# A change to a kernel

A Trainium2 kernel in Tile. Each change is traced through the code before it is run; then its result is given, and at the end why.

## The inputs

From the reference program:

~~~python
D_MODEL = 1024
BATCH = 1
SEQ = 512
DEPTH = 1
HEAD_DIM = 64
ROPE_DIM = HEAD_DIM // 4
ROPE_THETA = 500000.0
DIFF_HEADS = 4
DIFF_V_DIM = 2 * HEAD_DIM
NSA_HEADS = 8
NSA_KV_HEADS = 2
NSA_GROUP = NSA_HEADS // NSA_KV_HEADS
N_BRANCH = 3
CMP_BLOCK = 32
CMP_STRIDE = 16
CMP_HIDDEN = 4 * HEAD_DIM
SEL_BLOCK = 64
SEL_TOP_N = 16
WINDOW = 512
D_FF = 2816
Q_BLOCK = 128
SEL_Q_CHUNK = 64
MIX_WIDTH = DIFF_HEADS * DIFF_V_DIM + NSA_HEADS * HEAD_DIM
IN_SIZES = (DIFF_HEADS * 2 * HEAD_DIM, DIFF_HEADS * 2 * HEAD_DIM, DIFF_HEADS * DIFF_V_DIM,
            NSA_HEADS * HEAD_DIM) + (NSA_KV_HEADS * HEAD_DIM,) * 6 + (NSA_HEADS * N_BRANCH,)
IN_WIDTH = sum(IN_SIZES)
EPS = 1e-6
NEG_INF = -1e30
FORCE_SCORE = 1e9
kernel_name = "hymba_diffattn_nsa_macaron_layer"
_drawn_inputs = setup_inputs
def setup_inputs(seed: int = 0) -> dict:
    key = jax.random.key(seed)
    ks = jax.random.split(key, 26)
    f32 = jnp.float32
    L = DEPTH
    def w(k, shape, fan_in):
        return jax.random.normal(k, shape, f32) * fan_in ** -0.5
    def gain(k, n):
        return 1.0 + 0.1 * jax.random.normal(k, (L, n), f32)
    return {
        'x': jax.random.normal(ks[0], (BATCH, SEQ, D_MODEL), f32),
        'ff1_norm_pre': gain(ks[1], D_MODEL),
        'ff1_w_gate': w(ks[2], (L, D_MODEL, D_FF), D_MODEL),
        'ff1_w_up': w(ks[3], (L, D_MODEL, D_FF), D_MODEL),
        'ff1_w_down': w(ks[4], (L, D_FF, D_MODEL), D_FF),
        'ff1_norm_post': gain(ks[5], D_MODEL),
        'mix_norm_pre': gain(ks[6], D_MODEL),
        'w_in': w(ks[7], (L, D_MODEL, IN_WIDTH), D_MODEL),
        'lambda_q1': 0.1 * jax.random.normal(ks[8], (L, HEAD_DIM), f32),
        'lambda_k1': 0.1 * jax.random.normal(ks[9], (L, HEAD_DIM), f32),
        'lambda_q2': 0.1 * jax.random.normal(ks[10], (L, HEAD_DIM), f32),
        'lambda_k2': 0.1 * jax.random.normal(ks[11], (L, HEAD_DIM), f32),
        'diff_subln': gain(ks[12], DIFF_V_DIM),
        'cmp_pe_k': 0.1 * jax.random.normal(ks[13], (L, CMP_BLOCK, HEAD_DIM), f32),
        'cmp_k_w1': w(ks[14], (L, CMP_BLOCK * HEAD_DIM, CMP_HIDDEN), CMP_BLOCK * HEAD_DIM),
        'cmp_k_w2': w(ks[15], (L, CMP_HIDDEN, HEAD_DIM), CMP_HIDDEN),
        'cmp_pe_v': 0.1 * jax.random.normal(ks[16], (L, CMP_BLOCK, HEAD_DIM), f32),
        'cmp_v_w1': w(ks[17], (L, CMP_BLOCK * HEAD_DIM, CMP_HIDDEN), CMP_BLOCK * HEAD_DIM),
        'cmp_v_w2': w(ks[18], (L, CMP_HIDDEN, HEAD_DIM), CMP_HIDDEN),
        'w_out': w(ks[19], (L, MIX_WIDTH, D_MODEL), MIX_WIDTH),
        'mix_norm_post': gain(ks[20], D_MODEL),
        'ff2_norm_pre': gain(ks[21], D_MODEL),
        'ff2_w_gate': w(ks[22], (L, D_MODEL, D_FF), D_MODEL),
        'ff2_w_up': w(ks[23], (L, D_MODEL, D_FF), D_MODEL),
        'ff2_w_down': w(ks[24], (L, D_FF, D_MODEL), D_FF),
        'ff2_norm_post': gain(ks[25], D_MODEL),
    }
def setup_inputs(seed=0):
    import zlib
    import numpy as np
    out = dict(_drawn_inputs(seed))
    spreads = {}
    factors = {'lambda_k1': 8.0, 'lambda_q2': 8.0, 'cmp_pe_k': 8.0}
    for name, (base, spread) in spreads.items():
        noise = np.random.default_rng([zlib.crc32(name.encode()), seed]).standard_normal(out[name].shape)
        drawn = base * np.exp(spread * noise) if base else spread * noise
        out[name] = jnp.asarray(drawn.astype(out[name].dtype))
    for name, factor in factors.items():
        out[name] = (out[name] * factor).astype(out[name].dtype)
    return out
~~~

## The kernel

This version passes the check below.

~~~python
import math
from contextlib import ExitStack
import concourse.bass as bass
import concourse.tile as tile
from concourse import mybir
from concourse.masks import make_identity
from concourse._compat import with_exitstack
F32 = mybir.dt.float32
F32R = mybir.dt.float32r
BF16 = mybir.dt.bfloat16
AF = mybir.ActivationFunctionType
ALU = mybir.AluOpType
AX = mybir.AxisListType
P = 128
D = 1024
S = 512
KT = D // P
NT = S // P
DFF = 2816
NF = DFF // P
WIN = 2840
DH = 64
NH = 8
NG = 2
HG = 4
DIFF_H = 4
NCB = 31
CHID = 256
EPS = 1e-6
NEG = -1e30
LAMBDA_INIT = 0.8 - 0.6 * math.exp(0.0)
TAIL = 4
HEAD = 2
RING = 6
class Stream:
    def __init__(self, nc, raw, ring, ahead):
        self.nc, self.raw, self.ring, self.ahead = nc, raw, ring, ahead
        self.specs, self.made, self.taken = [], [], 0
    def add(self, src, a, b, eng=None):
        self.specs.append((src, a, b, eng or self.nc.vector))
    def _make(self):
        nc = self.nc
        i = len(self.made)
        src, a, b, eng = self.specs[i]
        n = a * b
        raw = self.raw.tile([P, 1024], F32, name=f"raw{i}", tag="raw", bufs=4)
        rv = raw[:, :n].rearrange("p (a b) -> p a b", a=a)
        nc.sync.dma_start(rv, src)
        t = self.ring.tile([P, 2, 1024], F32R, name=f"wp{i}", tag="ring", bufs=RING)
        nc.scalar.copy(t[:, 0, :n], raw[:, :n])
        eng.tensor_sub(t[:, 1, :n], raw[:, :n], t.bitcast(F32)[:, 0, :n])
        self.made.append(tuple(t[:, j, :n].rearrange("p (a b) -> p a b", a=a) for j in range(2)))
    def prefetch(self, n):
        while len(self.made) < min(len(self.specs), n):
            self._make()
    def next(self):
        self.prefetch(self.taken + self.ahead)
        w = self.made[self.taken]
        self.made[self.taken] = None
        self.taken += 1
        return w
@with_exitstack
def layer(ctx: ExitStack, tc: tile.TileContext, io, out):
    nc = tc.nc
    cst = ctx.enter_context(tc.tile_pool(name="cst", bufs=1))
    sb = ctx.enter_context(tc.tile_pool(name="sb", bufs=1))
    ident = cst.tile([P, P], F32, name="ident")
    make_identity(nc, ident)
    identb = cst.tile([P, P], BF16, name="identb")
    nc.vector.tensor_copy(identb, ident)
    mhalf = cst.tile([P, 4], F32, name="mhalf")
    nc.vector.memset(mhalf, -0.5)
    def slot8(name, dtype=F32R):
        return sb.tile([P, 4, 512], dtype, name=name, tag="A", bufs=11)
    def slot4(name, shape, dtype=F32):
        return sb.tile(shape, dtype, name=name, tag="M", bufs=5)
    def slot2(name, shape, dtype=F32):
        return sb.tile(shape, dtype, name=name, tag="S", bufs=14)
    def small(name, shape, dtype=F32):
        return sb.tile(shape, dtype, name=name, tag="sm", bufs=24)
    x_res = []
    def gain(name, factor):
        g = slot4(name + "_g", [P, D])
        nc.sync.dma_start(g, bass.AP(tensor=io[name].tensor, offset=io[name].offset, ap=[[0, P], [1, D]]))
        nc.vector.tensor_scalar(g, g, factor, None, op0=ALU.mult)
        return g
    ws = Stream(nc, sb, sb, RING - 1)
    def add_ffn(f):
        for c in range(NF):
            for w in ("gate", "up"):
                ws.add(io[f"{f}_w_{w}"][0, :, c * P:(c + 1) * P].rearrange("(k p) f -> p k f", p=P), KT, P)
        for c in range(NF):
            ws.add(io[f"{f}_w_down"][0, c * P:(c + 1) * P, :].rearrange("p (a b) -> p a b", a=2), 2, 512)
    def add_in(c0, n):
        for j in range(4):
            ws.add(io["w_in"][0, 256 * j:256 * (j + 1), c0:c0 + n].rearrange("(k p) f -> p k f", p=P), 2, n,
                   nc.gpsimd)
    add_ffn("ff1")
    add_in(2048, 512)
    add_in(2560, 280)
    for w in "kv":
        for j in range(4):
            ws.add(io[f"cmp_{w}_w1"][0, 512 * j:512 * (j + 1), :].rearrange("(k p) f -> p k f", p=P), 4, CHID,
                   nc.gpsimd)
    for c0 in (1536, 512, 1024, 0):
        add_in(c0, 512)
    for k in (4, 5, 6, 7, 0, 1, 2, 3):
        ws.add(io["w_out"][0, k * P:(k + 1) * P, :].rearrange("p (a b) -> p a b", a=2), 2, 512, nc.gpsimd)
    add_ffn("ff2")
    def rstd(ss, n, second=None):
        w = ss.shape[-1]
        ms = small("ms", [P, w])
        nc.vector.tensor_scalar(ms, ss, second if second is not None else 0.0, n * EPS, op0=ALU.add, op1=ALU.add)
        r = small("r", [P, w])
        nc.gpsimd.tensor_tensor(r, ms, mhalf[:, :w], op=ALU.pow)
        return r
    def split(hi, lo, src):
        nc.scalar.copy(hi, src)
        nc.vector.tensor_sub(lo, src, hi.bitcast(F32))
    def new_xT(name):
        return [[slot8(f"{name}{p}{j}") for j in range(2)] for p in "hl"]
    def prenorm(t, g, xT, bank):
        x = x_res[t]
        junk = slot2("junk", [P, D], BF16)
        ss = small("ss", [P, 1])
        nc.scalar.activation(junk, x, AF.Square, accum_out=ss)
        r = rstd(ss, D)
        xn = slot4("xn", [P, D])
        nc.vector.scalar_tensor_tensor(xn, x, r, g, op0=ALU.mult, op1=ALU.mult)
        def transposes():
            for j in range(2):
                ps = bank(f"xt{j}")
                for k in range(4):
                    nc.tensor.transpose(ps[:, k * P:(k + 1) * P], xn[:, (4 * j + k) * P:(4 * j + k + 1) * P], ident)
                sl = slice(t * P, (t + 1) * P)
                split(xT[0][j][:, :, sl], xT[1][j][:, :, sl], ps.rearrange("p (k q) -> p k q", k=4))
        return transposes
    def postnorm(t, y, g):
        x = x_res[t]
        ss = small("ss2", [P, 2])
        for j in range(2):
            junk = slot2("junk", [P, 512], BF16)
            nc.scalar.activation(junk, y[j], AF.Square, accum_out=ss[:, j:j + 1])
        r = rstd(ss[:, 0:1], D, ss[:, 1:2])
        for j in range(2):
            sl = slice(j * 512, (j + 1) * 512)
            tmp = slot2("tmp", [P, 512])
            nc.vector.scalar_tensor_tensor(tmp, y[j], r, g[:, sl], op0=ALU.mult, op1=ALU.mult)
            nc.vector.tensor_add(x[:, sl], x[:, sl], tmp)
    def mm3(ps, a, b, start, stop):
        nc.tensor.matmul(ps, a[0], b[0], start=start, stop=False)
        nc.tensor.matmul(ps, a[0], b[1], start=False, stop=False)
        nc.tensor.matmul(ps, a[1], b[0], start=False, stop=stop)
    def ffn(f, xT, bank, between, after):
        h = [slot8(f"{f}h{j}", F32) for j in range((NF + 3) // 4)]
        def hv(c):
            return h[c // 4][:, c % 4, :]
        def chunk(c, wg, wu, t0, t1):
            n = t1 - t0
            ps = []
            for w in (wg, wu):
                p = bank("gu")[:, :n]
                for k in range(KT):
                    mm3(p, (w[0][:, k, :], w[1][:, k, :]),
                        tuple(xT[s][k // 4][:, k % 4, t0:t1] for s in range(2)), k == 0, k == KT - 1)
                ps.append(p)
            sg = slot2("sg", [P, 512])
            nc.scalar.activation(sg[:, :n], ps[0], AF.Silu)
            nc.vector.tensor_mul(hv(c)[:, t0:t1], sg[:, :n], ps[1])
        w = [(ws.next(), ws.next()) for _ in range(HEAD)]
        for j in range(2):
            between(j)
            for c in range(HEAD):
                chunk(c, *w[c], j * S // 2, (j + 1) * S // 2)
        for c in range(HEAD, NF):
            chunk(c, ws.next(), ws.next(), 0, S)
        y = [[bank("y") for _ in range(2)] for _ in range(NT)]
        def split_h(c):
            hh, hl = slot2("hh", [P, S], F32R), slot2("hl", [P, S], F32R)
            split(hh, hl, hv(c))
            return hh, hl
        def down(c, t, a, w):
            sl = slice(t * P, (t + 1) * P)
            for s, r in ((0, 0), (0, 1), (1, 0)):
                for j in range(2):
                    nc.tensor.matmul(y[t][j], a[s][:, sl], w[r][:, j, :], start=c == 0 and s + r == 0,
                                     stop=c == NF - 1 and s == 1)
        for c in range(NF - TAIL):
            a, w = split_h(c), ws.next()
            for t in range(NT):
                down(c, t, a, w)
        aw = [(split_h(c), ws.next()) for c in range(NF - TAIL, NF)]
        for t in range(NT):
            for c in range(TAIL):
                down(NF - TAIL + c, t, *aw[c])
            after(t, y[t])
    for t in range(NT):
        x = sb.tile([P, D], F32, name=f"x{t}", tag="x", bufs=4)
        nc.sync.dma_start(x, io["x"][0, t * P:(t + 1) * P, :])
        x_res.append(x)
        if t == 0:
            g1 = gain("ff1_norm_pre", math.sqrt(D))
            ws.prefetch(2)
    trig = cst.tile([P, NT, 4, 8], F32, name="trig")
    cmask = cst.tile([P, NT, 33], F32, name="cmask")
    dmask = cst.tile([P, P], F32, name="dmask")
    with tc.tile_pool(name="ps1", bufs=1, space=bass.MemoryType.PSUM, reuse_waits="tile") as ps1:
        def bank1(name):
            return ps1.tile([P, 512], F32, name=name, tag="b", bufs=8)
        xT = new_xT("xa")
        todo = [prenorm(t, g1, xT, bank1) for t in range(NT)]
        def between(j):
            for f in todo[2 * j:2 * j + 2]:
                f()
        xTm = []
        turn = []
        def after1(t, y):
            if t == 0:
                xTm.append(new_xT("xb"))
                after1.g = (gain("ff1_norm_post", 0.5 * math.sqrt(D)), gain("mix_norm_pre", math.sqrt(D)))
            postnorm(t, y, after1.g[0])
            turn.append(prenorm(t, after1.g[1], xTm[0], lambda n: bt(n)))
            if t in (2, 3):
                turn.pop(0)()
        psm = []
        def bp(name):
            return bank1(name) if not psm else psm[0].tile([P, 512], F32, name=name, tag="p", bufs=2)
        def bs(name):
            return psm[0].tile([P, 512], F32, name=name, tag="s", bufs=3)
        def bt(name):
            return bank1(name) if not psm else psm[0].tile([P, 512], F32, name=name, tag="t", bufs=2)
        def by(name):
            return bs(name)
        def bv(name):
            return psm[0].tile([P, 512], F32, name=name, tag="v", bufs=1)
        ffn("ff1", xT, bank1, between, after1)
        xT = xTm[0]
    nc.sync.dma_start(trig, io["trig"].rearrange("(t p) a b -> p t a b", p=P))
    nc.sync.dma_start(cmask, io["cmask"].rearrange("(t p) c -> p t c", p=P))
    nc.sync.dma_start(dmask, io["dmask"])
    mp = ExitStack()
    psm.append(mp.enter_context(tc.tile_pool(name="psm", bufs=1, space=bass.MemoryType.PSUM, reuse_waits="tile")))
    dmb = cst.tile([P, P], BF16, name="dmb")
    nc.vector.tensor_copy(dmb, dmask)
    cmb = cst.tile([P, NT, HG, 32], BF16, name="cmb")
    nc.vector.tensor_copy(cmb, cmask[:, :, None, :32].to_broadcast([P, NT, HG, 32]))
    lamt = slot2("lamt", [P, 4, DH])
    for j, n in enumerate(("lambda_q1", "lambda_k1", "lambda_q2", "lambda_k2")):
        nc.sync.dma_start(lamt[:, j, :], bass.AP(tensor=io[n].tensor, offset=io[n].offset, ap=[[0, P], [1, DH]]))
    lp = slot2("lp", [P, 2, DH])
    nc.vector.tensor_mul(lp, lamt[:, 0::2, :], lamt[:, 1::2, :])
    ls = cst.tile([P, 2], F32, name="ls")
    nc.vector.tensor_reduce(ls, lp, axis=AX.X, op=ALU.add)
    le = cst.tile([P, 2], F32, name="le")
    nc.scalar.activation(le, ls, AF.Exp)
    nlam = cst.tile([P, 1], F32, name="nlam")
    nc.vector.tensor_sub(nlam, le[:, 1:2], le[:, 0:1])
    nc.vector.tensor_scalar(nlam, nlam, 1.0, -LAMBDA_INIT, op0=ALU.mult, op1=ALU.add)
    gsub = cst.tile([P, 2 * DH], F32, name="gsub")
    nc.sync.dma_start(gsub, bass.AP(tensor=io["diff_subln"].tensor, offset=io["diff_subln"].offset,
                                    ap=[[0, P], [1, 2 * DH]]))
    nc.vector.tensor_scalar(gsub, gsub, math.sqrt(2 * DH) * (1.0 - LAMBDA_INIT), None, op0=ALU.mult)
    def project_k(ps, t, w, n, j):
        for k in (2 * j, 2 * j + 1):
            sl = slice(t * P, (t + 1) * P)
            mm3(ps[:, :n], tuple(xT[s][k // 4][:, k % 4, sl] for s in range(2)),
                tuple(w[j][s][:, k % 2, :] for s in range(2)), k == 0, k == KT - 1)
    def project(t, w, n):
        ps = bp("pr")
        for j in range(4):
            project_k(ps, t, w, n, j)
        return ps
    def rope(dst, src, t, n, o):
        r = dst.shape[2]
        xr = src.rearrange("p (n d) -> p n d", d=DH)[:, :, :16].rearrange("p n (a b) -> p n a b", a=2)
        cs = slot2("cs", [P, 2, n, 2, 8])
        for j in range(2):
            nc.vector.tensor_mul(cs[:, j], xr, trig[:, t, o + j, None, None, :].to_broadcast([P, n, 2, 8]))
        def half(j, a):
            return cs[:, j, :, a, None, :].to_broadcast([P, n, r, 8])
        nc.vector.tensor_sub(dst[:, :, :, 0:8], half(0, 0), half(1, 1))
        nc.vector.tensor_add(dst[:, :, :, 8:16], half(0, 1), half(1, 0))
    def transposed(dup, j0, n):
        ps = bt("tp")
        for j in range(n):
            nc.tensor.transpose(ps[:, j * P:(j + 1) * P], dup[:, j0 + j].rearrange("p a b -> p (a b)"), ident)
        return ps[:, :n * P].rearrange("p (n q) -> p n q", n=n)
    def stacked(dst, ps):
        nc.scalar.copy(dst, ps)
        nc.vector.tensor_sub(dst[DH:], ps[DH:], dst.bitcast(F32)[DH:])
    kT = [slot4(f"kT{b}", [P, NG, S], F32R) for b in range(2)]
    vN = [[slot2(f"v{b}{p}", [P, NT, P], F32R) for p in "hl"] for b in range(2)]
    kc2 = slot4("kc2", [P, 4, 256])
    gates = cst.tile([P, NT, NH, 3], F32, name="gates")
    def keys(b, t, src):
        dup = slot2("kdup", [P, NG, 2, DH])
        nc.scalar.copy(dup, src.rearrange("p (n d) -> p n d", d=DH)[:, :, None, :].to_broadcast([P, NG, 2, DH]))
        rope(dup, src, t, NG, 0)
        return lambda: stacked(kT[b][:, :, t * P:(t + 1) * P], transposed(dup, 0, NG))
    def group_a(t, w):
        ps = project(t, w, 512)
        cd = slot2("cdup", [P, 4, 2, DH])
        nc.scalar.copy(cd, ps[:, :256].rearrange("p (n d) -> p n d", d=DH)[:, :, None, :].to_broadcast([P, 4, 2, DH]))
        kt = keys(0, t, ps[:, 256:384])
        split(vN[0][0][:, t, :], vN[0][1][:, t, :], ps[:, 384:512])
        def rest():
            pc = transposed(cd, 0, 4)
            us = slice(t * DH, (t + 1) * DH)
            nc.scalar.copy(kc2[:DH, :, us], pc[:DH, :, 0::2])
            nc.vector.tensor_copy(kc2[DH:, :, us], pc[DH:, :, 1::2])
            kt()
        return rest
    def group_b(t, w):
        ps = project(t, w, 280)
        kt = keys(1, t, ps[:, 0:128])
        split(vN[1][0][:, t, :], vN[1][1][:, t, :], ps[:, 128:256])
        gt = gates[:, t].rearrange("p h b -> p (h b)")
        nc.scalar.activation(gt, ps[:, 256:280], AF.Exp, scale=-1.0)
        nc.vector.tensor_scalar(gt, gt, 1.0, 1.0, op0=ALU.mult, op1=ALU.add)
        nc.vector.reciprocal(gt, gt)
        nc.vector.tensor_scalar(gates[:, t, :, 0], gates[:, t, :, 0], cmask[:, t, 32:33], None, op0=ALU.mult)
        return kt
    M = NG * NCB
    kcT = cst.tile([P, NG, 32], F32R, name="kcT")
    nc.vector.memset(kcT.bitcast(F32), 0.0)
    vc = [cst.tile([32, NG, DH], F32R, name=f"vc{p}") for p in "hl"]
    def windows(i, n):
        pe = cst.tile([P, 16], F32, name=f"pe{n}")
        a = io[f"cmp_pe_{n}"]
        nc.sync.dma_start(pe, bass.AP(tensor=a.tensor, offset=a.offset, ap=[[1, P], [P, 16]]))
        X = slot8(f"X{n}", F32R).rearrange("p a b -> p (a b)").rearrange("p (s r) -> p s r", s=2)
        xr = slot4(f"xr{n}", [P, 16, NG, NCB])
        for g in range(NG):
            base = kc2[:, 2 * i + g, :]
            win = bass.AP(tensor=base.tensor, offset=base.offset, ap=[base.ap[0], [1, 16], [8, NCB]])
            nc.vector.tensor_add(xr[:, :, g, :], win, pe[:, :, None].to_broadcast([P, 16, NCB]))
        split(X[:, 0, :16 * M], X[:, 1, :16 * M], xr.rearrange("p j g c -> p (j g c)"))
        return X
    def hidden(X):
        ps = bp("cm")
        for j in range(4):
            w = ws.next()
            for q in range(4):
                k = 4 * j + q
                mm3(ps[:M, :CHID], tuple(X[:, s, k * M:(k + 1) * M] for s in range(2)),
                    tuple(w[s][:, q, :] for s in range(2)), k == 0, k == 15)
        pre = slot2("pre", [M, CHID])
        nc.scalar.copy(pre, ps[:M, :CHID])
        u = slot2("gu", [M, CHID])
        nc.vector.tensor_mul(u, pre, pre)
        nc.vector.tensor_scalar(u, u, 0.044715, 1.0, op0=ALU.mult, op1=ALU.add)
        nc.vector.tensor_mul(u, u, pre)
        nc.scalar.activation(u, u, AF.Tanh, scale=math.sqrt(2.0 / math.pi))
        nc.vector.scalar_tensor_tensor(u, u, 1.0, pre, op0=ALU.add, op1=ALU.mult)
        return u
    def compressed(n, u):
        w2r = slot2("w2r", [P, 2, DH])
        nc.sync.dma_start(w2r, io[f"cmp_{n}_w2"][0].rearrange("(k p) d -> p k d", p=P))
        dup = 2 if n == "k" else 1
        w2 = [slot2("w2", [P, 2, dup, DH], F32R) for p in "hl"]
        split(w2[0], w2[1], w2r[:, :, None, :].to_broadcast([P, 2, dup, DH]))
        pt = bt("ht")
        for k in range(2):
            nc.tensor.transpose(pt[:, k * DH:k * DH + M], u[:, k * P:(k + 1) * P], ident[:M, :M])
        hT = [slot2(f"hT{p}", [P, 2, M], F32R) for p in "hl"]
        pv = pt[:, :2 * DH].rearrange("p (k m) -> p k m", k=2)[:, :, :M]
        nc.scalar.activation(hT[0], pv, AF.Copy, scale=0.5)
        nc.vector.scalar_tensor_tensor(hT[1], pv, 0.5, hT[0].bitcast(F32), op0=ALU.mult, op1=ALU.subtract)
        def rest():
            ps = bt("c2")
            if n == "k":
                for k in range(2):
                    mm3(ps[:, :M], tuple(w2[s][:, k].rearrange("p a d -> p (a d)") for s in range(2)),
                        tuple(hT[s][:, k, :] for s in range(2)), k == 0, k == 1)
                stacked(kcT[:, :, :NCB], ps[:, :M].rearrange("p (g c) -> p g c", g=NG))
            else:
                for g in range(NG):
                    for k in range(2):
                        mm3(ps[:NCB, g * DH:(g + 1) * DH],
                            tuple(hT[s][:, k, g * NCB:(g + 1) * NCB] for s in range(2)),
                            tuple(w2[s][:, k, 0, :] for s in range(2)), k == 0, k == 1)
                split(vc[0][:NCB], vc[1][:NCB], ps[:NCB, :P].rearrange("p (g d) -> p g d", g=NG))
        return rest
    qT, qd, dk, dv = {}, {}, [], []
    def doubled(src, t, scaled):
        dup = slot4("qdup", [P, NH, 2, DH])
        nc.scalar.activation(dup, src.rearrange("p (n d) -> p n d", d=DH)[:, :, None, :].to_broadcast([P, NH, 2, DH]),
                             AF.Copy, scale=0.125 if scaled else 1.0)
        rope(dup, src, t, NH, 2 if scaled else 0)
        return dup
    def queries_T(key):
        q = slot8("qT").rearrange("p a b -> p (a b)").rearrange("p (s h q) -> p s h q", s=2, h=NH)
        for j in range(2):
            split(q[:, 0, 4 * j:4 * j + 4, :], q[:, 1, 4 * j:4 * j + 4, :], transposed(qd[key], 4 * j, 4))
        qT[key] = q
    def scores(q, h, k, i):
        L = (i + 1) * P
        ps = bs("sc")
        nc.tensor.matmul(ps[:, :L], q[:, 0, h, :], k[:, :L], start=True, stop=False)
        nc.tensor.matmul(ps[:, :L], q[:, 1, h, :], k[:, :L], start=False, stop=False)
        nc.tensor.matmul(ps[:, L - P:L], identb, dmb, start=False, stop=True)
        return ps[:, :L]
    def exps(ps, i, total):
        L = (i + 1) * P
        nm = small("nm", [P, 1])
        nc.vector.tensor_reduce(nm, ps, axis=AX.X, op=ALU.max, negate=True)
        p = slot2("p", [P, S])
        nc.scalar.activation(p[:, :L], ps, AF.Exp, bias=nm, accum_out=total)
        return p
    oN = slot8("oN", F32)
    accs = {}
    def nsa_compressed(i, g):
        st = {}
        def s():
            q, gt = qT["n", i], gates[:, i, g * HG:(g + 1) * HG, :]
            sc = bs("sc")[:, :HG * 32].rearrange("p (h c) -> p h c", h=HG)
            for h in range(HG):
                for e in range(2):
                    nc.tensor.matmul(sc[:, h, :], q[:, e, g * HG + h, :], kcT[:, g, :], start=h + e == 0, stop=False)
            nc.tensor.matmul(sc, identb, cmb[:, i], start=False, stop=True)
            mx = small("mx", [P, HG])
            nc.vector.tensor_reduce(mx, sc, axis=AX.X, op=ALU.max)
            pc = st["p"] = slot2("pc", [P, HG, 32])
            nc.vector.tensor_sub(pc, sc, mx[:, :, None].to_broadcast([P, HG, 32]))
            nc.scalar.activation(pc, pc, AF.Exp)
            l = small("l", [P, HG])
            nc.vector.tensor_reduce(l, pc, axis=AX.X, op=ALU.add)
            cf = small("cf", [P, HG])
            nc.vector.reciprocal(cf, l)
            nc.vector.tensor_mul(cf, cf, gt[:, :, 0])
            nc.vector.tensor_mul(pc, pc, cf[:, :, None].to_broadcast([P, HG, 32]))
        def t():
            pt = bt("ct")[:32]
            for h in range(HG):
                nc.tensor.transpose(pt[:, h * P:(h + 1) * P], st["p"][:, h, :], ident)
            st["t"] = slot2("ch", [32, S], F32R), slot2("cl", [32, S], F32R)
            split(*st["t"], pt)
        def v():
            acc = accs[i, g] = bv("acc")
            mm3(acc[:DH], tuple(vc[e][:NCB, g, :] for e in range(2)), tuple(x[:NCB] for x in st["t"]), True, False)
        return [(0.9, s)], [(0.5, t), (0.65, v)]
    def nsa_full(i, g, b):
        st = {"p": []}
        L = (i + 1) * P
        def s(h):
            if h == 0:
                st["l"] = small("l", [P, HG])
            sc = scores(qT["n", i], g * HG + h, kT[b][:, g, :], i)
            st["p"].append(exps(sc, i, st["l"][:, h:h + 1]))
            if h == HG - 1:
                cf = small("cf", [P, HG])
                nc.vector.reciprocal(cf, st["l"])
                nc.vector.tensor_mul(cf, cf, gates[:, i, g * HG:(g + 1) * HG, 1 + b])
                for p, j in zip(st["p"], range(HG)):
                    nc.vector.tensor_scalar(p[:, :L], p[:, :L], cf[:, j:j + 1], None, op0=ALU.mult)
        def t(kb):
            pt = bt("pt")
            for h in range(HG):
                nc.tensor.transpose(pt[:, h * P:(h + 1) * P], st["p"][h][:, kb * P:(kb + 1) * P], ident)
            st["t", kb] = slot2("th", [P, S], F32R), slot2("tl", [P, S], F32R)
            split(*st["t", kb], pt)
        def v(kb):
            acc = accs[i, g]
            mm3(acc[:DH], tuple(vN[b][e][:, kb, g * DH:(g + 1) * DH] for e in range(2)), st["t", kb],
                False, b == 1 and kb == i)
            if b == 1 and kb == i:
                qs = slice(i * P, (i + 1) * P)
                av = acc[:DH].rearrange("p (a e q) -> p a e q", a=2, e=2)
                nc.scalar.copy(oN[:DH, 2 * g:2 * g + 2, qs], av[:, :, 0, :])
                nc.vector.tensor_copy(oN[DH:, 2 * g:2 * g + 2, qs], av[:, :, 1, :])
        first = [(0.06 + 0.107 * (i + 1), lambda h=h: s(h)) for h in range(HG)]
        second = [(0.45, lambda: t(0))]
        for kb in range(1, i + 1):
            second += [(0.45, lambda kb=kb: t(kb)), (0.65, lambda kb=kb: v(kb - 1))]
        return first, second + [(0.65, lambda: v(i))]
    oT = []
    od = {}
    def diff(i, h):
        st = {"p": []}
        L = (i + 1) * P
        def s(m):
            if m == 0:
                st["l"] = small("l", [P, 2])
                if h == 0:
                    od[i] = slot2("o", [P, DIFF_H, P])
            j = 2 * h + m
            sc = scores(qT["d", i], j, dk[j // 4][:, j % 4, :], i)
            st["p"].append(exps(sc, i, st["l"][:, m:m + 1]))
            if m == 1:
                p = st["p"]
                r = small("cf", [P, 2])
                nc.vector.reciprocal(r, st["l"])
                nc.vector.tensor_mul(r[:, 1:2], r[:, 1:2], nlam)
                nc.vector.tensor_scalar(p[0][:, :L], p[0][:, :L], r[:, 0:1], None, op0=ALU.mult)
                nc.vector.scalar_tensor_tensor(p[0][:, :L], p[1][:, :L], r[:, 1:2], p[0][:, :L],
                                               op0=ALU.mult, op1=ALU.add)
        def t():
            pt = bt("pt")
            for kb in range(i + 1):
                nc.tensor.transpose(pt[:, kb * P:(kb + 1) * P], st["p"][0][:, kb * P:(kb + 1) * P], ident)
            st["t"] = slot2("th", [P, S], F32R), slot2("tl", [P, S], F32R)
            split(st["t"][0][:, :L], st["t"][1][:, :L], pt[:, :L])
        def v():
            if h % 2 == 0:
                accs["d", i] = bv("acc").rearrange("p (h d) -> p h d", h=4)
            acc = accs["d", i][:, h % 2, :]
            th, tl = st["t"]
            vs = slice(h * P, (h + 1) * P)
            for kb in range(i + 1):
                ks = slice(kb * P, (kb + 1) * P)
                nc.tensor.matmul(acc, th[:, ks], dv[0][:, kb, vs], start=h % 2 == 0 and kb == 0, stop=False)
                nc.tensor.matmul(acc, th[:, ks], dv[1][:, kb, vs], start=False, stop=False)
                nc.tensor.matmul(acc, tl[:, ks], dv[0][:, kb, vs], start=False, stop=h % 2 == 1 and kb == i)
            if h % 2 == 1:
                nc.scalar.copy(od[i][:, h - 1:h + 1, :], accs["d", i][:, :2, :])
        first = [(0.06 + 0.107 * (i + 1), lambda m=m: s(m)) for m in range(2)]
        return first, [(0.11 * (i + 1), t), (0.32 * (i + 1), v)]
    def diff_norm(i):
        o = od[i]
        sq = slot2("sq", [P, DIFF_H, P])
        nc.scalar.activation(sq, o, AF.Square)
        ss = small("ss4", [P, DIFF_H])
        nc.vector.tensor_reduce(ss, sq, axis=AX.X, op=ALU.add)
        r = rstd(ss, 2 * DH)
        for h in range(DIFF_H):
            nc.vector.scalar_tensor_tensor(o[:, h, :], o[:, h, :], r[:, h:h + 1], gsub, op0=ALU.mult, op1=ALU.mult)
    def diff_T(i):
        if len(oT[0]) == 1:
            for s in range(2):
                oT[s].append(slot8(f"oD{s}"))
        pt = bt("ot")
        for h in range(DIFF_H):
            nc.tensor.transpose(pt[:, h * P:(h + 1) * P], od[i][:, h, :], ident)
        sl = slice(i * P, (i + 1) * P)
        split(oT[0][1][:, :, sl], oT[1][1][:, :, sl], pt.rearrange("p (h q) -> p h q", h=4))
    yn = []
    def out_proj(t, k0, w, done):
        sl = slice(t * P, (t + 1) * P)
        y = []
        def step(k):
            if not y:
                y.extend(bp("y") for _ in range(2))
            if not w[k]:
                w[k].append(ws.next())
            for s, r in ((0, 0), (0, 1), (1, 0)):
                for j in range(2):
                    nc.tensor.matmul(y[j], oT[s][k0][:, k, sl], w[k][0][r][:, j, :],
                                     start=k + s + r == 0, stop=k == 3 and s == 1)
            if k == 3:
                done(t, y)
        return [(1.3, lambda k=k: step(k)) for k in range(4)]
    def part(t, j):
        return yn[t // 2][:, 2 * (t % 2) + j, :]
    def keep(t, y):
        if t == 0:
            yn.extend(slot8(f"yn{j}", F32) for j in range(2))
        for j in range(2):
            nc.scalar.copy(part(t, j), y[j])
    xTf = []
    def after_mix(t, y):
        if t == 0:
            after_mix.g = (gain("mix_norm_post", math.sqrt(D)), gain("ff2_norm_pre", math.sqrt(D)))
            xTf.append(new_xT("xc"))
        for j in range(2):
            nc.vector.tensor_add(part(t, j), part(t, j), y[j])
        y = [part(t, j) for j in range(2)]
        postnorm(t, y, after_mix.g[0])
        turn.append(prenorm(t, after_mix.g[1], xTf[0], lambda n: bt(n)))
    def projection(get, t, n, then):
        st = {}
        def step(k):
            if k == 0:
                st["ps"] = bp("pr")
            project_k(st["ps"], t, get(), n, k)
            if k == 3:
                then(st["ps"])
        return [(1.3, lambda k=k: step(k)) for k in range(4)]
    def group(n, then):
        w = []
        def get():
            if not w:
                w.extend(ws.next() for _ in range(4))
            return w
        steps, late = [], None
        for t in range(NT):
            box = []
            p = projection(get, t, n, lambda ps, t=t, box=box: box.append(then(t, ps)))
            if late is not None:
                p.insert(2, late)
            steps += p
            late = (0.9, lambda box=box: box[0] and box[0]())
        return steps, late
    def weave(main, fill):
        tm, tf = sum(c for c, _ in main), sum(c for c, _ in fill)
        dm = df = 0.0
        fill = list(fill)
        for c, f in main:
            f()
            dm += c
            while fill and df * tm < dm * tf:
                df += fill[0][0]
                fill.pop(0)[1]()
        for _, f in fill:
            f()
    def merge(a, b):
        r = []
        ta, tb = sum(c for c, _ in a) or 1, sum(c for c, _ in b) or 1
        ia = ib = 0
        ca = cb = 0.0
        while ia < len(a) or ib < len(b):
            if ib >= len(b) or (ia < len(a) and ca / ta <= cb / tb):
                ca += a[ia][0]
                r.append(a[ia])
                ia += 1
            else:
                cb += b[ib][0]
                r.append(b[ib])
                ib += 1
        return r
    def run(steps):
        for _, f in steps:
            f()
    w = [ws.next() for _ in range(4)]
    late = []
    for t in range(NT):
        late.append(group_a(t, w))
        if t < 2:
            turn.pop(0)()
        if t:
            late.pop(0)()
    wb = [ws.next() for _ in range(4)]
    lb = [group_b(0, wb)]
    late.pop(0)()
    X = [windows(0, "k"), windows(1, "v")]
    for t in range(1, NT):
        lb.append(group_b(t, wb))
        lb.pop(0)()
    uk = hidden(X[0])
    lb.pop(0)()
    uv = hidden(X[1])
    ck = compressed("k", uk)
    def then_q(t, ps):
        qd["n", t] = doubled(ps, t, True)
    def then_dk(t, ps):
        if t == 0:
            dk.extend(slot8(f"dk{j}") for j in range(2))
        dup = doubled(ps, t, False)
        def rest():
            for j in range(2):
                stacked(dk[j][:, :, t * P:(t + 1) * P], transposed(dup, 4 * j, 4))
        return rest
    def then_dv(t, ps):
        if t == 0:
            dv.extend(slot8(f"dv{p}") for p in "hl")
        split(dv[0][:, t, :], dv[1][:, t, :], ps)
    dqn = []
    def then_dq(t, ps):
        if t == 0:
            dqn.append(slot8("dqn", F32))
        v = dqn[0][:, t, :].rearrange("p (n r d) -> p n r d", n=NH, r=1)
        nc.scalar.mul(v[:, :, 0, :], ps.rearrange("p (n d) -> p n d", d=DH), 0.125)
        rope(v, ps, t, NH, 2)
    def diff_dup(t):
        dup = slot4("qdup", [P, NH, 2, DH])
        v = dqn[0][:, t, :].rearrange("p (n d) -> p n d", d=DH)
        nc.scalar.copy(dup, v[:, :, None, :].to_broadcast([P, NH, 2, DH]))
        qd["d", t] = dup
    gq, _ = group(512, then_q)
    per = len(gq) // NT
    nq_steps = [gq[0:4], gq[4:9], gq[9:14], gq[14:19]]
    run(nq_steps[0])
    cv = compressed("v", uv)
    ck()
    run(nq_steps[1])
    cv()
    queries_T(("n", 0))
    fill = nq_steps[2] + nq_steps[3]
    for then in (then_dk, then_dv, then_dq):
        steps, tail = group(512, then)
        fill += steps + [tail]
    main, second = [], []
    for i in range(NT):
        units = [u for g in range(NG) for u in (nsa_compressed(i, g), nsa_full(i, g, 0), nsa_full(i, g, 1))]
        for n, (a, b) in enumerate(units):
            main += merge(a, second)
            second = b
            if n == len(units) - 2 and i + 1 < NT:
                main.append((0.9, lambda i=i: queries_T(("n", i + 1))))
    main += second
    weave(main, fill)
    diff_dup(0)
    queries_T(("d", 0))
    oT.extend([slot8(f"oN{s}")] for s in range(2))
    for j in range(4):
        split(oT[0][0][:, j], oT[1][0][:, j], oN[:, j])
    wn, wd = [[] for _ in range(4)], [[] for _ in range(4)]
    stages, second = [], []
    for i in range(NT):
        main = []
        for h in range(DIFF_H):
            a, b = diff(i, h)
            main += merge(a, second)
            second = b
            if h == 0:
                if i:
                    main.append((0, lambda i=i: diff_norm(i - 1)))
                if i + 1 < NT:
                    main.append((0, lambda i=i: diff_dup(i + 1)))
            if h == 2 and i + 1 < NT:
                main.append((0.9, lambda i=i: queries_T(("d", i + 1))))
        stages.append(main)
    weave(stages[0] + stages[1], [x for t in range(NT) for x in out_proj(t, 0, wn, keep)])
    diff_T(0)
    weave(stages[2], out_proj(0, 1, wd, after_mix))
    diff_T(1)
    third = out_proj(1, 1, wd, after_mix)
    weave(stages[3], third[:2] + [(0.9, lambda: turn.pop(0)())] + third[2:])
    diff_T(2)
    run(second)
    third = out_proj(2, 1, wd, after_mix)
    run(third[:2])
    turn.pop(0)()
    run(third[2:])
    diff_norm(3)
    turn.pop(0)()
    diff_T(3)
    run(out_proj(3, 1, wd, after_mix))
    mp.close()
    with tc.tile_pool(name="ps2", bufs=1, space=bass.MemoryType.PSUM, reuse_waits="tile") as ps2:
        def bank2(name):
            return ps2.tile([P, 512], F32, name=name, tag="b", bufs=8)
        def after2(t, y):
            if t == 0:
                after2.g = gain("ff2_norm_post", 0.5 * math.sqrt(D))
            postnorm(t, y, after2.g)
            nc.sync.dma_start(out[0, t * P:(t + 1) * P, :], x_res[t])
        def between2(j):
            if j:
                turn.pop(0)()
        def bt(name):
            return bank2(name)
        ffn("ff2", xTf[0], bank2, between2, after2)
_INS = ["x", "ff1_norm_pre", "ff1_w_gate", "ff1_w_up", "ff1_w_down", "ff1_norm_post", "mix_norm_pre", "w_in",
        "lambda_q1", "lambda_k1", "lambda_q2", "lambda_k2", "diff_subln", "cmp_pe_k", "cmp_k_w1", "cmp_k_w2",
        "cmp_pe_v", "cmp_v_w1", "cmp_v_w2", "w_out", "mix_norm_post", "ff2_norm_pre", "ff2_w_gate", "ff2_w_up",
        "ff2_w_down", "ff2_norm_post"]
def _constants(np):
    f = np.float32
    inv = f(500000.0) ** (-np.arange(0, 16, 2, dtype=f) / f(16))
    ang = np.arange(S, dtype=f)[:, None] * inv[None, :]
    cos, sin = np.cos(ang), np.sin(ang)
    trig = np.stack([cos, sin, cos * f(0.125), sin * f(0.125)], axis=1).astype(f)
    t = np.arange(S)[:, None]
    c = np.arange(32)[None, :]
    valid = (16 * c + 31 <= t) & (c < NCB)
    cmask = np.concatenate([np.where(valid, f(0), f(NEG)), (t >= 31).astype(f)], axis=1).astype(f)
    i = np.arange(P)
    dmask = np.where(i[None, :] <= i[:, None], f(0), f(NEG)).astype(f)
    return {"trig": trig, "cmask": cmask, "dmask": dmask}
def kernel(**inputs):
    import numpy as np
    import concourse.bacc as bacc
    from concourse.bass_utils import run_bass_kernel_spmd
    nc = bacc.Bacc("TRN2", target_bir_lowering=False, num_devices=1, dynamic_dma_scratch_size=1024)
    arrays = {n: np.ascontiguousarray(inputs[n]) for n in _INS}
    arrays.update(_constants(np))
    io = {n: nc.dram_tensor(n, a.shape, F32, kind="ExternalInput").ap() for n, a in arrays.items()}
    out = nc.dram_tensor("out", (1, S, D), F32, kind="ExternalOutput").ap()
    with tile.TileContext(nc) as tc:
        layer(tc, io, out)
    r = run_bass_kernel_spmd(nc, [arrays], core_ids=[0])
    return r.results[0]["out"]
~~~

## The check

Each version is built for the chip and then run in the instruction-level simulator with its race detector on. The run must end, and the outputs must be finite and agree with the reference within bounds. A version can fail by a data race, a semaphore race, a deadlock, NaN or inf, wrong values, a read of memory that it has not written, or a refusal by the build. The simulator fills memory that was never written with NaN and refuses most reads of bytes that still belong to an earlier tile. Tile gives a tile its slot at its first write; tiles of one tag take their slots in the order in which the code first writes them, while other ready work may be reordered; a deadlock over slots is found when the kernel is built.

## Change 1, to the kernel above

~~~diff
--- before.py
+++ after.py
@@ -91,21 +91,22 @@
                 ws.add(io[f"{f}_w_{w}"][0, :, c * P:(c + 1) * P].rearrange("(k p) f -> p k f", p=P), KT, P)
         for c in range(NF):
             ws.add(io[f"{f}_w_down"][0, c * P:(c + 1) * P, :].rearrange("p (a b) -> p a b", a=2), 2, 512)
-    def add_in(c0, n):
+    def add_in(c0, n, engs):
         for j in range(4):
             ws.add(io["w_in"][0, 256 * j:256 * (j + 1), c0:c0 + n].rearrange("(k p) f -> p k f", p=P), 2, n,
-                   nc.gpsimd)
+                   engs[j % len(engs)])
     add_ffn("ff1")
-    add_in(2048, 512)
-    add_in(2560, 280)
+    both = (nc.vector, nc.gpsimd)
+    add_in(2048, 512, both)
+    add_in(2560, 280, both)
     for w in "kv":
         for j in range(4):
             ws.add(io[f"cmp_{w}_w1"][0, 512 * j:512 * (j + 1), :].rearrange("(k p) f -> p k f", p=P), 4, CHID,
-                   nc.gpsimd)
+                   both[j % 2])
     for c0 in (1536, 512, 1024, 0):
-        add_in(c0, 512)
+        add_in(c0, 512, (nc.gpsimd,))
     for k in (4, 5, 6, 7, 0, 1, 2, 3):
-        ws.add(io["w_out"][0, k * P:(k + 1) * P, :].rearrange("p (a b) -> p a b", a=2), 2, 512, nc.gpsimd)
+        ws.add(io["w_out"][0, k * P:(k + 1) * P, :].rearrange("p (a b) -> p a b", a=2), 2, 512, both[k % 2])
     add_ffn("ff2")
     def rstd(ss, n, second=None):
         w = ss.shape[-1]
@@ -151,7 +152,7 @@
         nc.tensor.matmul(ps, a[0], b[0], start=start, stop=False)
         nc.tensor.matmul(ps, a[0], b[1], start=False, stop=False)
         nc.tensor.matmul(ps, a[1], b[0], start=False, stop=stop)
-    def ffn(f, xT, bank, between, after):
+    def ffn(f, xT, bank, between, after, halves=(0, 1)):
         h = [slot8(f"{f}h{j}", F32) for j in range((NF + 3) // 4)]
         def hv(c):
             return h[c // 4][:, c % 4, :]
@@ -168,8 +169,8 @@
             nc.scalar.activation(sg[:, :n], ps[0], AF.Silu)
             nc.vector.tensor_mul(hv(c)[:, t0:t1], sg[:, :n], ps[1])
         w = [(ws.next(), ws.next()) for _ in range(HEAD)]
-        for j in range(2):
-            between(j)
+        for n, j in enumerate(halves):
+            between(n)
             for c in range(HEAD):
                 chunk(c, *w[c], j * S // 2, (j + 1) * S // 2)
         for c in range(HEAD, NF):
@@ -488,12 +489,11 @@
             st["p"].append(exps(sc, i, st["l"][:, m:m + 1]))
             if m == 1:
                 p = st["p"]
-                r = small("cf", [P, 2])
+                r = st["r"] = small("cf", [P, 2])
                 nc.vector.reciprocal(r, st["l"])
-                nc.vector.tensor_mul(r[:, 1:2], r[:, 1:2], nlam)
-                nc.vector.tensor_scalar(p[0][:, :L], p[0][:, :L], r[:, 0:1], None, op0=ALU.mult)
-                nc.vector.scalar_tensor_tensor(p[0][:, :L], p[1][:, :L], r[:, 1:2], p[0][:, :L],
-                                               op0=ALU.mult, op1=ALU.add)
+                c = small("c", [P, 1])
+                nc.vector.scalar_tensor_tensor(c, r[:, 1:2], nlam, st["l"][:, 0:1], op0=ALU.mult, op1=ALU.mult)
+                nc.vector.scalar_tensor_tensor(p[0][:, :L], p[1][:, :L], c, p[0][:, :L], op0=ALU.mult, op1=ALU.add)
         def t():
             pt = bt("pt")
             for kb in range(i + 1):
@@ -501,18 +501,15 @@
             st["t"] = slot2("th", [P, S], F32R), slot2("tl", [P, S], F32R)
             split(st["t"][0][:, :L], st["t"][1][:, :L], pt[:, :L])
         def v():
-            if h % 2 == 0:
-                accs["d", i] = bv("acc").rearrange("p (h d) -> p h d", h=4)
-            acc = accs["d", i][:, h % 2, :]
+            acc = bv("acc")[:, :P]
             th, tl = st["t"]
             vs = slice(h * P, (h + 1) * P)
             for kb in range(i + 1):
                 ks = slice(kb * P, (kb + 1) * P)
-                nc.tensor.matmul(acc, th[:, ks], dv[0][:, kb, vs], start=h % 2 == 0 and kb == 0, stop=False)
+                nc.tensor.matmul(acc, th[:, ks], dv[0][:, kb, vs], start=kb == 0, stop=False)
                 nc.tensor.matmul(acc, th[:, ks], dv[1][:, kb, vs], start=False, stop=False)
-                nc.tensor.matmul(acc, tl[:, ks], dv[0][:, kb, vs], start=False, stop=h % 2 == 1 and kb == i)
-            if h % 2 == 1:
-                nc.scalar.copy(od[i][:, h - 1:h + 1, :], accs["d", i][:, :2, :])
+                nc.tensor.matmul(acc, tl[:, ks], dv[0][:, kb, vs], start=False, stop=kb == i)
+            nc.scalar.activation(od[i][:, h, :], acc, AF.Copy, scale=st["r"][:, 0:1])
         first = [(0.06 + 0.107 * (i + 1), lambda m=m: s(m)) for m in range(2)]
         return first, [(0.11 * (i + 1), t), (0.32 * (i + 1), v)]
     def diff_norm(i):
@@ -552,13 +549,13 @@
     def part(t, j):
         return yn[t // 2][:, 2 * (t % 2) + j, :]
     def keep(t, y):
-        if t == 0:
+        if not yn:
             yn.extend(slot8(f"yn{j}", F32) for j in range(2))
         for j in range(2):
             nc.scalar.copy(part(t, j), y[j])
     xTf = []
     def after_mix(t, y):
-        if t == 0:
+        if not xTf:
             after_mix.g = (gain("mix_norm_post", math.sqrt(D)), gain("ff2_norm_pre", math.sqrt(D)))
             xTf.append(new_xT("xc"))
         for j in range(2):
@@ -575,14 +572,14 @@
             if k == 3:
                 then(st["ps"])
         return [(1.3, lambda k=k: step(k)) for k in range(4)]
-    def group(n, then):
+    def group(n, then, order=range(NT)):
         w = []
         def get():
             if not w:
                 w.extend(ws.next() for _ in range(4))
             return w
         steps, late = [], None
-        for t in range(NT):
+        for t in order:
             box = []
             p = projection(get, t, n, lambda ps, t=t, box=box: box.append(then(t, ps)))
             if late is not None:
@@ -590,18 +587,18 @@
             steps += p
             late = (0.9, lambda box=box: box[0] and box[0]())
         return steps, late
-    def weave(main, fill):
-        tm, tf = sum(c for c, _ in main), sum(c for c, _ in fill)
+    def weave(main, fill, ready=None):
+        tm, tf = sum(x[0] for x in main), sum(x[0] for x in fill)
         dm = df = 0.0
         fill = list(fill)
-        for c, f in main:
-            f()
-            dm += c
-            while fill and df * tm < dm * tf:
+        for x in main:
+            x[1]()
+            dm += x[0]
+            while fill and df * tm < dm * tf and (ready is None or fill[0][2] in ready):
                 df += fill[0][0]
                 fill.pop(0)[1]()
-        for _, f in fill:
-            f()
+        for x in fill:
+            x[1]()
     def merge(a, b):
         r = []
         ta, tb = sum(c for c, _ in a) or 1, sum(c for c, _ in b) or 1
@@ -655,7 +652,7 @@
         split(dv[0][:, t, :], dv[1][:, t, :], ps)
     dqn = []
     def then_dq(t, ps):
-        if t == 0:
+        if not dqn:
             dqn.append(slot8("dqn", F32))
         v = dqn[0][:, t, :].rearrange("p (n r d) -> p n r d", n=NH, r=1)
         nc.scalar.mul(v[:, :, 0, :], ps.rearrange("p (n d) -> p n d", d=DH), 0.125)
@@ -676,7 +673,7 @@
     queries_T(("n", 0))
     fill = nq_steps[2] + nq_steps[3]
     for then in (then_dk, then_dv, then_dq):
-        steps, tail = group(512, then)
+        steps, tail = group(512, then, (3, 2, 1, 0) if then is then_dq else range(NT))
         fill += steps + [tail]
     main, second = [], []
     for i in range(NT):
@@ -686,45 +683,54 @@
             second = b
             if n == len(units) - 2 and i + 1 < NT:
                 main.append((0.9, lambda i=i: queries_T(("n", i + 1))))
-    main += second
-    weave(main, fill)
-    diff_dup(0)
-    queries_T(("d", 0))
+    lead = main
+    tail = second
+    order = (3, 2, 1, 0)
+    weave(lead, fill)
+    diff_dup(order[0])
+    queries_T(("d", order[0]))
     oT.extend([slot8(f"oN{s}")] for s in range(2))
-    for j in range(4):
-        split(oT[0][0][:, j], oT[1][0][:, j], oN[:, j])
+    def nsa_split():
+        for j in range(4):
+            split(oT[0][0][:, j], oT[1][0][:, j], oN[:, j])
     wn, wd = [[] for _ in range(4)], [[] for _ in range(4)]
-    stages, second = [], []
-    for i in range(NT):
-        main = []
+    ready = set()
+    def need(t, steps):
+        return [(c, f, t) for c, f in steps]
+    def ready_T(i):
+        diff_T(i)
+        ready.add(i)
+    main, second = [], tail
+    for n, i in enumerate(order):
+        after = order[n + 1] if n + 1 < NT else None
+        before = order[n - 1] if n else None
         for h in range(DIFF_H):
             a, b = diff(i, h)
             main += merge(a, second)
             second = b
             if h == 0:
-                if i:
-                    main.append((0, lambda i=i: diff_norm(i - 1)))
-                if i + 1 < NT:
-                    main.append((0, lambda i=i: diff_dup(i + 1)))
-            if h == 2 and i + 1 < NT:
-                main.append((0.9, lambda i=i: queries_T(("d", i + 1))))
-        stages.append(main)
-    weave(stages[0] + stages[1], [x for t in range(NT) for x in out_proj(t, 0, wn, keep)])
-    diff_T(0)
-    weave(stages[2], out_proj(0, 1, wd, after_mix))
-    diff_T(1)
-    third = out_proj(1, 1, wd, after_mix)
-    weave(stages[3], third[:2] + [(0.9, lambda: turn.pop(0)())] + third[2:])
-    diff_T(2)
-    run(second)
-    third = out_proj(2, 1, wd, after_mix)
-    run(third[:2])
+                if n == 0:
+                    main.append((0, nsa_split))
+                    main.append((0, lambda: ready.add("n")))
+                else:
+                    main.append((0, lambda t=before: diff_norm(t)))
+                if after is not None:
+                    main.append((0, lambda t=after: diff_dup(t)))
+            if h == 1 and before is not None:
+                main.append((0.45, lambda t=before: ready_T(t)))
+            if h == 2 and after is not None:
+                main.append((0.9, lambda t=after: queries_T(("d", t))))
+    main += second
+    fill = need("n", [x for t in order for x in out_proj(t, 0, wn, keep)])
+    for t in order[:3]:
+        fill += need(t, out_proj(t, 1, wd, after_mix))
+        if t != order[0]:
+            fill.insert(len(fill) - 2, (0.9, lambda: turn.pop(0)(), t))
+    weave(main, fill, ready)
+    diff_norm(order[3])
     turn.pop(0)()
-    run(third[2:])
-    diff_norm(3)
-    turn.pop(0)()
-    diff_T(3)
-    run(out_proj(3, 1, wd, after_mix))
+    diff_T(order[3])
+    run(out_proj(order[3], 1, wd, after_mix))
     mp.close()
     with tc.tile_pool(name="ps2", bufs=1, space=bass.MemoryType.PSUM, reuse_waits="tile") as ps2:
         def bank2(name):
@@ -739,7 +745,7 @@
                 turn.pop(0)()
         def bt(name):
             return bank2(name)
-        ffn("ff2", xTf[0], bank2, between2, after2)
+        ffn("ff2", xTf[0], bank2, between2, after2, (1, 0))
 _INS = ["x", "ff1_norm_pre", "ff1_w_gate", "ff1_w_up", "ff1_w_down", "ff1_norm_post", "mix_norm_pre", "w_in",
         "lambda_q1", "lambda_k1", "lambda_q2", "lambda_k2", "diff_subln", "cmp_pe_k", "cmp_k_w1", "cmp_k_w2",
         "cmp_pe_v", "cmp_v_w1", "cmp_v_w2", "w_out", "mix_norm_post", "ff2_norm_pre", "ff2_w_gate", "ff2_w_up",
~~~

### Trace

1. Hunks in order.
- `add_in`, cmp_w1 and w_out: the lo-half subtract alternates between vector and gpsimd. Tags ring and raw are kept.
- `ffn`: gains `halves`. ff2 runs half 1 first.
- `diff.s`: adds a small `c` [P,1]. `p[0]` stays unnormalised.
- `diff.v`: one bank per head (tag v, bufs 1), evacuated with scale `r0`.
- `keep`, `after_mix`, `then_dq`: the allocation guards become "list is empty".
- `group(order)`: dq tokens run 3,2,1,0.
- `weave(ready)`: fill steps are gated by a tag.
- Tail: diff tiles run 3,2,1,0. NSA's last `second` moves into the diff main list, and the out_proj fill is one gated list. Tag A (bufs 11) gets a new order of first writes.

2. Engine alternation: `eng.tensor_sub(t[:, 1, :n], raw..., t.bitcast(F32)...)` reads SBUF and writes SBUF, which is legal on both engines. All operands start at partition 0.

3. Algebra: before, p0·r0 + p1·r1·nlam. Now c = r1·nlam·l0 and the result is (p0 + p1·c)·r0. Since r0·l0 = 1, the two agree. `nlam` [P,1] is a tensor input and `r[:, 1:2]` the scalar, all in SBUF. The evacuation reads PSUM with a [P,1] scale, written earlier by `reciprocal`.

4. Bank use in `v`: each head opens with `start=kb == 0`, which clears has_written over its bank, and later matmuls accumulate. With a bank per head no second group shares it. The tail's NSA `v(3)` writes the earlier `accs[3,1]`. `merge(a, second)` puts it before diff(3,0).v, which comes with h=1. `nsa_split` follows that merge, so oN is complete.

5. Weight order: the stream supplies dk, dv, dq, then w_out 4..7, then 0..3. The fill takes wn at t=3 first, then wd. `if not w[k]` keeps them, so the order matches.

6. Gating: can `turn.pop` find an empty list? The first pop has tag 2 and sits after two steps of out_proj(2,1). after_mix(3) ends the preceding four steps, so the list holds one closure. The second pop takes token 2. Before the last projection token 1 is popped, and between2(1) pops token 0. With halves (1,0), half 1 needs tokens 2 and 3, which are ready. Half 0 needs 0 and 1, also ready.

7. Tag A during the first weave: main without `second` costs about 79.7, fill about 85.4. `dqn` is first written near main 61.8. The qT for NSA tile 3 comes near 52: xb 4, oN 1, dk 2, dv 2, qT 2 = 11. At `dqn`, qT2 is gone: 4+1+2+2+1+1 = 11. It fits.

8. Tag A in the diff phase. After the first weave xb is released. Live: dk 2, dv 2, dqn 1, qTd3 1, oT-n 2 and yn 2 = 10. qTd2 makes 11, then qTd3 is released after diff(3,3). `ready_T(3)` at n=1, h=1 adds oD 2. The second may wait for oT-n, which the remaining wn steps release without any A slot. Then qTd1 brings dk 2, dv 2, dqn, yn 2, oD 2, qTd2, qTd1 to 11. That closes too.

9. Where does the first write of xc (4 tiles) fall relative to qTd0, queued at n=2, h=2? Costs are needed.
- tf = 28·1.3 + 2·0.9 = 38.2.
- tm = 4.4 + (4·0.48 + 2.576·10 = 27.68) + 3·0.45 + 3·0.9 = 36.13. The ratio is 1.0573.
- dm after n=0: 4.4 + 3.904 + 5.16 + 0.9 = 14.364.
- n=1: 3.048 + 5.59 + 1.35 gives 24.352.
- n=2, h=0: 0.548 + 1.29 gives 26.19. h=1: 0.548 + 0.86 gives 27.598. ready_T(2) gives 28.048.
- Until then the fill stands at df = 26.0 (wn 20.8 + t=3 5.2), held by `fill[0][2] in ready`.
- After ready_T(2), dm·ratio = 29.66. Steps run at df 26.0 and 27.3, and then the pop at 28.6, since 28.6 < 29.66.

So token 3's `transposes()` is written before `queries_T(("d", 0))`, and its two splits first-write all four xc tiles.

10. Live A tiles at that pop: dqn ended with `diff_dup(0)` at n=2, h=0. Left are dk 2, dv 2, yn 2, oD 2, qTd1 = 9. Two slots are free, for the j=0 pair of xc. The j=1 pair can obtain qTd1's slot after diff(1,3)'s scores, and yn[1]'s slot after after_mix(2), because `yn[t // 2]` holds tokens 2 and 3. Neither needs an A slot, so xc completes: dk 2 + dv 2 + yn[0] + oD 2 + xc 4 = 11.

11. Then qTd0 is the twelfth. Who can release a slot?
- dk: read by `scores(qT["d", 0], ...)`, which needs qTd0.
- dv: read by diff(0,h).v, which needs those scores.
- oD: read by out_proj(0,1), after diff_T(0), which needs diff(0).
- yn[0]: read by after_mix(0), same chain.
- xc: read by ff2's chunks in both halves, including token 0.

Every holder waits for qTd0, and qTd0 waits for a holder. Tiles of one tag take slots in code order, so qTd0 cannot overtake xc.

12. Does the old code escape by the same count? There `queries_T(("d", 3))` was in stage 2 and the first pop in stage 3. The last qT already held a slot, and dk could drain through its scores to feed xc. The new order reverses that pair.

13. Weighing: algebra, banks, weights and gating hold. The slot cycle on tag A follows from fixed code order, not timing, so the build should meet it first. The forecast is a deadlock over the 11 slots of tag A at the query tile for diff tile 0.

Verdict before the run: it deadlocks (chance of passing: 5 in 100).

### Result

The version deadlocked.

~~~text
DeadlockException: Deadlock detected!
Tile wp108_5887 (needed by I-5888, InstTensorCopy from kernel.py::50) is waiting for a slot of tag 'ring' of pool 'sb' (bufs=6); all of that tag's slots are held by wp102_5413, wp103_5424, wp104_5435, wp105_5446, wp106_5818, wp107_5848.
Tile raw112_6577 (needed by I-6578, InstDMACopy from kernel.py::48) is waiting for a slot of tag 'raw' of pool 'sb' (bufs=4); all of that tag's slots are held by raw108_5885, raw109_5924, raw110_6567, raw111_6572.
Tile qT_6187 (needed by I-6193, InstTensorCopy from kernel.py::119) is waiting for a slot of tag 'A' of pool 'sb' (bufs=11); all of that tag's slots are held by dk0_3839, dk1_3840, dvh_4461, dvl_4462, oD0_5796, oD1_5797, xch0_5941, xch1_5942, xcl0_5943, xcl1_5944, yn0_5455.
Tile pt_6211 (needed by I-6212, InstMatmult from kernel.py::500) is waiting for a slot of tag 't' of pool 'psm' (bufs=2); all of that tag's slots are held by tp_6188, tp_6195.
If the tiles on a line above must be live at the same time, raise bufs= for their tag or give some of them another tag.
  line 775, in kernel: with tile.TileContext(nc) as tc:
~~~

## Trying a fix

Step 11 found this cycle: `qT_6187`, the query tile of diff tile 0, waits on tag 'A' while the 11 named holders include `xch0_5941` to `xcl1_5944`. The first gated pop must follow `queries_T(("d", 0))`; gating it keeps the reversed order and every weight order.

~~~diff
--- before.py
+++ after.py
@@ -701,4 +701,7 @@
         diff_T(i)
         ready.add(i)
+    def ready_q(i):
+        queries_T(("d", i))
+        ready.add(("q", i))
     main, second = [], tail
     for n, i in enumerate(order):
@@ -720,5 +723,5 @@
                 main.append((0.45, lambda t=before: ready_T(t)))
             if h == 2 and after is not None:
-                main.append((0.9, lambda t=after: queries_T(("d", t))))
+                main.append((0.9, lambda t=after: ready_q(t)))
     main += second
     fill = need("n", [x for t in order for x in out_proj(t, 0, wn, keep)])
@@ -726,5 +729,5 @@
         fill += need(t, out_proj(t, 1, wd, after_mix))
         if t != order[0]:
-            fill.insert(len(fill) - 2, (0.9, lambda: turn.pop(0)(), t))
+            fill.insert(len(fill) - 2, (0.9, lambda: turn.pop(0)(), ("q", order[3])))
     weave(main, fill, ready)
     diff_norm(order[3])
~~~

At `qTd0` the A holders are dk 2, dv 2, yn 2, oD 2 and `qTd1`, so it is the tenth. The four xc tiles then take the free slot and those released by `qTd1`, `yn1` and dk, whose readers no longer wait for a slot of tag A. Token 3's `xn` stays longer on tag M: two gains, `xn` and one `qdup` make 4 of 5. The remaining risk is a numeric or slot fault that the deadlock hid. Chance of passing: 86 in 100.

The patched version passed the check.

The pass confirms that writing `qTd0` before xc breaks the cycle; the patched version was not run on a chip. The patch cures the fault, and the first gated pop and the two fill steps right behind it, the last two of `out_proj(2, 1)`, take a later place in the code. The same order of first writes can be had from the other side: by the slot count, `queries_T(("d", 0))` could instead be appended before `ready_T(2)`, leaving the pop in place; that was not tried. The pass proves no other hunk alone.

## Why change 1 failed

The rule is the check's: tiles of one tag are first written in code order, and a full tag waits for a release.

The original kernel had the same `slot8` oD tiles and bufs=11. It wrote `queries_T(("d", 3))` in stage 2 and the first pop of an `after_mix` closure in stage 3, so dk and dv could still drain.

On a chip. The build stops while the instructions are being ordered, so no program exists and nothing reaches a chip.

The trace in hindsight. Steps 9 to 11 decided it. Their 36.13, 38.2, 1.0573, 28.048 and 29.66 recount exactly, and the predicted holder list is the message's, yn0 alone included.

Step 7 is false in two positions, neither of which changes its counts. The qT for NSA tile 3 "comes near 52": `queries_T` is appended at n == 4, after 43.73 + 1.8 = 45.5. `dqn` is "near main 61.8": its step is issued once df = 64.9 passes, so dm is about 60.5. Both moments still total 11. Step 3 swaps the roles in the `c` instruction: by the argument order of `scalar_tensor_tensor(c, r[:, 1:2], nlam, st["l"][:, 0:1], ...)`, `r[:, 1:2]` is a tensor input and `nlam` the scalar; the product is the same. Step 1 is too wide on `add_in`: only the first two calls alternate engines, and the four later ones pass `(nc.gpsimd,)`.

The failing run bears out step 10: xc did obtain all four slots while qT for diff tile 0 had none. The patched version leaves the algebra, the bank per head and the order of the weights as change 1 wrote them, and it passed, which supports steps 3 to 5 on those points.

To carry over. When a reordering or a cost-driven interleave moves the first write of long-lived tiles ahead of another tile of the same tag, work out the issue point from the weights. Then count that tag's live slots there, and ask of each holder whether its last reader needs the tile still to come.
